# A change to a kernel

A Trainium2 kernel in Tile. Each change is traced through the code before it is run; then its result is given, and at the end why.

## The inputs

From the reference program:

~~~python
D_MODEL = 1024
BATCH = 1
SEQ = 2048
DEPTH = 1
DEC_BATCH = 8
DEC_SEQ = 4
PAST_LEN = 2048
PAGE_SIZE = 128
ATT_HEAD_DIM = 64
ATT_HEADS = (D_MODEL // 2) // ATT_HEAD_DIM
ATT_KV_HEADS = ATT_HEADS // 4
ATT_GROUP = ATT_HEADS // ATT_KV_HEADS
ATT_WIDTH = ATT_HEADS * ATT_HEAD_DIM
WINDOW = 128
NUM_BUCKETS = 32
MAX_DISTANCE = 128
HG_KEY = 128
HG_VAL = 128
HG_HEADS = (D_MODEL // 2) // HG_VAL
HG_WIDTH = HG_HEADS * HG_VAL
HG_FDIM = HG_HEADS * HG_KEY
HG_CHUNK = 64
MIX_WIDTH = ATT_WIDTH + HG_WIDTH
D_FF = ((8 * D_MODEL // 3 + 127) // 128) * 128
CONV_W = 3
RMS_EPS = 1e-6
SPLITS = (ATT_WIDTH, ATT_KV_HEADS * ATT_HEAD_DIM, ATT_KV_HEADS * ATT_HEAD_DIM,
          HG_FDIM, HG_FDIM, HG_WIDTH, HG_WIDTH)
PROJ_WIDTH = sum(SPLITS)
SPLIT_IDX = [sum(SPLITS[:i + 1]) for i in range(len(SPLITS) - 1)]
kernel_name = 'hymba_swa_sink_hgrn2_convffn_step'
_first_inputs = setup_inputs
_narrow_inputs = setup_inputs
~~~

The reference program's inputs, by name, type and shape:

~~~text
x_prompt: float32 [1, 2048, 1024]
x_sample: float32 [8, 4, 1024]
cache_k_win: float32 [1, 8, 128, 2, 64]
cache_v_win: float32 [1, 8, 128, 2, 64]
state_hgrn: float32 [1, 8, 4, 128, 128]
state_conv: float32 [1, 8, 2, 2816]
norm1_g: float32 [1, 1024]
w_in: float32 [1, 1024, 2816]
attn_sinks: float32 [1, 8]
rel_bias: float32 [32, 8]
lb_gamma: float32 [2, 512]
attn_out_g: float32 [1, 512]
hg_out_g: float32 [1, 512]
w_out: float32 [1, 1024, 1024]
norm2_g: float32 [1, 1024]
w_ffn_in: float32 [1, 1024, 5632]
conv_w: float32 [1, 3, 2816]
conv_b: float32 [1, 2816]
w_ffn_out: float32 [1, 2816, 1024]
final_g: float32 [1024]
~~~

## The kernel

This version passes the check below. Parts that the changes do not touch are left out, as marked.

~~~python
from contextlib import ExitStack
import numpy as np
import concourse.bass as bass
import concourse.tile as tile
from concourse import mybir
from concourse._compat import with_exitstack
F32 = mybir.dt.float32
F32R = mybir.dt.float32r
I32 = mybir.dt.int32
U8 = mybir.dt.uint8
BF16 = mybir.dt.bfloat16
AF = mybir.ActivationFunctionType
ALU = mybir.AluOpType
AX = mybir.AxisListType
P = 128
SEQ = 2048
NS = 32
KT = 8
NH = 4
DFF = 2816
NFF = DFF // P
EPS = 1e-6
NEG = -1.0e30
LEVELS = (64, 32, 16, 8, 4, 2)
GROUPS = (2,) * 11
# ... lines 26 to 35 stand in the diff
TQ = [512, 512, 512, 544]
BLK = [[(0, 512)]] * 3 + [[(0, 272), (272, 272)]]
V_N1, V_N2, V_NF, V_AG, V_HG, V_LB, V_CW, V_CB, V_SK, V_SR = 0, 8, 16, 24, 28, 32, 40, 106, 128, 136
V_N = 137
C_ID, C_M1 = 0, 128
C_N = 144
ENG = {mybir.EngineType.PE, mybir.EngineType.DVE, mybir.EngineType.Activation}
@with_exitstack
def hybrid_step(ctx, tc, ins, outs):
    nc = tc.nc
    act = nc.scalar.activation
    dve = nc.vector
    cst = ctx.enter_context(tc.tile_pool(name="cst", bufs=1))
    wp = ctx.enter_context(tc.tile_pool(name="wp", bufs=2))
    xp = ctx.enter_context(tc.tile_pool(name="xp", bufs=1))
    sp = ctx.enter_context(tc.tile_pool(name="sp", bufs=1))
    pg = ctx.enter_context(tc.tile_pool(name="pg", bufs=1, space=bass.MemoryType.PSUM))
    pm = ctx.enter_context(tc.tile_pool(name="pm", bufs=1, space=bass.MemoryType.PSUM))
    dp = ctx.enter_context(tc.tile_pool(name="dp", bufs=1, space=bass.MemoryType.DRAM))
    NX, NA, NB, NL = 50, 8, 7, 4
    NRAW, NPAIR = 2, 3
    def xx(shape, name, dt=F32):
        return xp.tile(shape, dt, tag="xx", name=name, bufs=NX)
    def ta(shape, name, dt=F32):
        return xp.tile(shape, dt, tag="ta", name=name, bufs=NA)
    def tb(shape, name, dt=F32):
        return xp.tile(shape, dt, tag="tb", name=name, bufs=NB)
    def ld(shape, name, dt=F32):
        return xp.tile(shape, dt, tag="ld", name=name, bufs=NL)
    def gbank(shape, name):
        return pg.tile(shape, F32, tag="g", name=name, bufs=2)
    def sbank(shape, name):
        return mbank(shape, name)
    def obank(shape, name):
        return pm.tile(shape, F32, tag="o", name=name, bufs=2)
    def mbank(shape, name):
        return pm.tile(shape, F32, tag="m", name=name, bufs=4)
    ctx.enter_context(tc.manual_schedule(engines=ENG))
    def small(shape, name, bufs=4):
        return sp.tile(shape, F32, tag="s_" + name, name=name, bufs=bufs)
    def hilo(src, hi, lo):
        act(hi, src, AF.Copy)
        dve.tensor_tensor(out=lo, in0=src, in1=hi.bitcast(F32), op=ALU.subtract)
    order = []
# ... lines 80 to 87 stand in the diff
    wnext = {"load": 0, "split": 0, "take": 0, "done": 0}
    def load_weights(upto):
        while wnext["load"] < min(upto, wnext["split"] - len(halves) + NRAW, len(order)):
            i = wnext["load"]
            name, u, n = order[i]
            raws[i] = wp.tile([P, 1024], F32, tag="raw", name=f"wr{i}", bufs=NRAW)
            nc.sync.dma_start(raws[i][:, :n], ins[name][u])
            wnext["load"] += 1
    def split_lo():
        while halves:
            _, raw, hi, lo = halves.pop(0)
            dve.tensor_tensor(out=lo, in0=raw, in1=hi.bitcast(F32), op=ALU.subtract)
    def prefetch(upto):
        load_weights(len(order))
        while wnext["split"] < min(upto, wnext["done"] + NPAIR, len(order)):
            i = wnext["split"]
            n = order[i][2]
            if i not in raws:
                split_lo()
                load_weights(len(order))
            hi = wp.tile([P, 1024], F32R, tag="hl", name=f"wh{i}", bufs=2 * NPAIR)
            lo = wp.tile([P, 1024], F32R, tag="hl", name=f"wl{i}", bufs=2 * NPAIR)
            raw = raws.pop(i)
            act(hi[:, :n], raw[:, :n], AF.Copy)
            halves.append((i, raw[:, :n], hi[:, :n], lo[:, :n]))
            wtiles[i] = (hi, lo)
            wnext["split"] += 1
        load_weights(len(order))
    halves = []
    def take(name, u, width, first=True):
# ... lines 118 to 138 left out
    lanes = {"a": [], "h": [], "n": []}
# ... lines 140 to 159 left out
    def drain(*names):
        n = 0
        while any(lanes[x] for x in names):
            n += 1
            for x in names:
                step(x)
        if n > 1:
            drained.append((names, n))
    drained = []
    def apart(*gens):
        gens = list(gens)
        while gens:
            gens = [g for g in gens if next(g, "end") != "end"]
            step("a")
            step("h")
    vec = cst.tile([P, V_N], F32, tag="vec", name="vec")
# ... lines 176 to 178 left out
    ident = con[:, C_ID:C_ID + P]
# ... lines 180 to 218 left out
    def norm_hilo(q, key, get, n, goff, dim, dst, per=2, inplace=False):
        r = rms_rstd(sum_squares(accs.pop((key, q))), q, dim, f"{key}{q}")
        yield
        pend = None
        for k in range(n + 1):
            if k < n:
                x = get(k)
                h = x if inplace else tb([P, TQ[q]], f"h_{key}{q}")
                dve.scalar_tensor_tensor(out=h, in0=x, scalar=vec[:, goff + k:goff + k + 1], in1=r,
                                         op0=ALU.mult, op1=ALU.mult)
                hi = xx([P, TQ[q]], f"hi_{key}{q}_{k}_", F32R)
                act(hi, h, AF.Copy)
            if pend is not None:
                h0, hi0 = pend
                lo = xx([P, TQ[q]], f"lo_{key}{q}_{k - 1}_", F32R)
                dve.tensor_tensor(out=lo, in0=h0, in1=hi0.bitcast(F32), op=ALU.subtract)
                dst[0].append(hi0)
                dst[1].append(lo)
            pend = (h, hi)
            if k % per == per - 1 and k < n - 1:
                yield
    xn = {}
    xraw = {}
    def load_x(q, k, alloc=ld):
        t = alloc([P, TQ[q]], f"xr{q}_{k}_")
        nc.sync.dma_start(t, ins[f"x{q}"][:, k, :])
        return t
    def norm1_sum(q):
        if q == 0:
            xraw[0] = [load_x(q, k, xx) for k in range(KT)]
            return squares(q, "n1", xraw[0].__getitem__, KT)
        return squares(q, "n1", lambda k: load_x(q, k), KT, name="n1 " if q == 2 else "n1")
    def norm1(q):
# ... lines 252 to 260 stand in the diff
    lmask = cst.tile([P, 64 * 7], U8, tag="lmask", name="lmask")
    nc.sync.dma_start(lmask, ins["lmask"])
    one_b = xx([32, 392], "one_b")
    nc.sync.dma_start(one_b, ins["one_b"])
    msk_b = xx([8, 384], "msk_b")
    nc.sync.dma_start(msk_b, ins["msk_b"])
    anti = xx([P, P], "anti")
    nc.sync.dma_start(anti, ins["anti"])
    scr = dp.tile([8, 384], F32, tag="scr", name="scr")
    bias = []
    def build_bias():
        rps = mbank([8, 384], "rps")
        nc.tensor.matmul(rps, lhsT=one_b[:, 384:392], rhs=one_b[:, :384], start=True, stop=True)
        rsb = xx([8, 384], "rsb")
        dve.tensor_tensor(out=rsb, in0=rps, in1=msk_b, op=ALU.add)
        nc.sync.dma_start(scr, rsb)
        hks = []
        for h2 in range(4):
            hk = xx([P, 2, 256], "hk")
            s0 = scr[0:1, 0:256]
            nc.sync.dma_start(hk, bass.AP(tensor=s0.tensor, offset=s0.offset + 2 * h2 * 384,
                                          ap=[[1, P], [384, 2], [1, 256]]))
            hks.append(hk)
        yield
        yield
        for h2 in range(4):
            bps = mbank([P, 2, 256], "bps")
            nc.tensor.matmul(bps.rearrange("p a b -> p (a b)"), lhsT=anti, rhs=hks[h2].rearrange("p a b -> p (a b)"),
                             start=True, stop=True)
            bt = cst.tile([P, 2, 256], F32, tag=f"bias{h2}", name=f"bias{h2}")
# ... lines 291 to 293 left out
    def bias_sample():
        bias_s = xx([P, 2, 160], "bias_s")
# ... lines 296 to 332 left out
    ctail = cst.tile([P, NFF, 2], F32, tag="ctail", name="ctail")
    nc.gpsimd.memset(ctail, 0.0)
    kprev = [None]
    vprev = [None]
# ... lines 337 to 341 left out
    def prod(q, name, u, w, src, pname, hook=pause):
        xh, xl = src
        for o, n in BLK[q]:
            ps = gbank([P, n], pname)
            gemm(ps, [(w[0][:, k, :], w[1][:, k, :], xh[k][:, o:o + n], xl[k][:, o:o + n]) for k in range(KT)],
                 hook if o == 0 else None)
            yield o, n, ps
    def att_proj(q):
        T = TQ[q]
        st = {}
        st["k"] = kh, kl = xx([P, T], f"kh{q}", F32R), xx([P, T], f"kl{q}", F32R)
        vt = st["vt"] = xx([P, T], f"vt{q}")
        st["kraw"] = sp.tile([P, P + NS], F32, tag="kraw", name="kraw", bufs=1) if q == 3 else None
        for u in range(6):
            if u == 2:
                drain("a")
                qo = st["qo"] = xp.tile([P, 4, T], F32, tag="qo", name=f"qo{q}", bufs=1)
            w = take("w_in", u, P)
            for o, n, ps in prod(q, "w_in", u, w, xn[q], "ga"):
                if u == 0:
                    hi, lo = kh[:, o:o + n], kl[:, o:o + n]
                    act(hi, ps, AF.Copy)
                    dve.tensor_tensor(out=lo, in0=ps, in1=hi.bitcast(F32), op=ALU.subtract)
                    if q == 3 and o > 0:
                        dve.tensor_copy(st["kraw"], ps[:, n - NS - P:n])
                elif u == 1:
                    act(vt[:, o:o + n], ps, AF.Copy)
                else:
                    act(qo[:, u - 2, o:o + n], ps, AF.Copy, scale=0.125)
            if u == 5:
                lanes["a"].append(attention(q, st))
            done()
            tick()
    def attention(q, st):
        (kh, kl), vt, qo = st["k"], st["vt"], st["qo"]
        kj = kprev[0]
        vp = []
        def pad_v(j):
            vtp = mbank([P, P], "vtp")
            nc.tensor.transpose(vtp, vt[:, j * P:(j + 1) * P], ident)
            v = xx([P, 8, 64], "vpad", F32R)
            nc.gpsimd.memset(v.bitcast(F32), 0.0)
            src = vtp.rearrange("p (a d) -> p a d", a=2)
            act(v[:, 0:4:3, :], src, AF.Copy)
            dve.tensor_tensor(out=v[:, 4:8:3, :], in0=src, in1=v[:, 0:4:3, :].bitcast(F32), op=ALU.subtract)
            vp.append(v)
        if kj is not None:
            for t, s in zip(kj, (kh, kl)):
                dve.tensor_copy(t[:, P:256], s[:, 0:P].bitcast(F32))
        vlast = vprev[0]
        qhl = {}
        def split_q(j):
            qh, ql = tb([P, 4, P], "qh", F32R), tb([P, 4, P], "ql", F32R)
            hilo(qo[:, :, j * P:(j + 1) * P], qh, ql)
            qhl[j] = (qh, ql)
        split_q(0)
        pad_v(0)
        yield
        def scores(j, kv):
            has = not (q == 0 and j == 0)
            nk = 256 if has else P
            if j == 0:
                kc = kj if has else (kh[:, 0:P], kl[:, 0:P])
            else:
                kc = (kh[:, (j - 1) * P:(j + 1) * P], kl[:, (j - 1) * P:(j + 1) * P])
            vb = [vlast if j == 0 else vp[j - 1], vp[j]] if has else [vp[j]]
            qh, ql = qhl[j]
            r = slice(64 * kv, 64 * kv + 64)
            mx = small([P, 4], "mx")
            ngm = small([P, 4], "ngm")
            den = small([P, 4], "den")
            es = small([P, 4], "es")
            sink = vec[:, V_SK + 4 * kv:V_SK + 4 * kv + 4]
            pt = []
            for hp in range(2):
                sps_ = sbank([P, 2, nk], "sps")
                for c2 in range(2):
                    c = 2 * hp + c2
                    for i, (a, b) in enumerate(((qh, kc[0]), (qh, kc[1]), (ql, kc[0]))):
                        nc.tensor.matmul(sps_[:, c2, :], lhsT=a[r, c, :], rhs=b[r, :],
                                         start=(i == 0), stop=(i == 2))
                p_ = ta([P, 2, nk], "pp")
                h0 = 4 * kv + 2 * hp
                for c2 in range(2):
                    c = 2 * hp + c2
                    dve.tensor_tensor_reduce(out=p_[:, c2, :], in0=sps_[:, c2, :],
                                             in1=bias[h0 // 2][:, c2, 256 - nk:256], scale=1.0,
                                             scalar=sink[:, c:c + 1], op0=ALU.add, op1=ALU.max,
                                             accum_out=mx[:, c:c + 1])
                pt.append(p_)
            dve.tensor_scalar(out=ngm, in0=mx, scalar1=-1.0, scalar2=None, op0=ALU.mult)
            dve.tensor_tensor(out=es, in0=sink, in1=mx, op=ALU.subtract)
            act(es, es, AF.Exp)
            for c in range(4):
                act(pt[c // 2][:, c % 2, :], pt[c // 2][:, c % 2, :], AF.Exp, bias=ngm[:, c:c + 1],
                    accum_out=den[:, c:c + 1])
            return j, kv, pt, vb, nk, den, es
        def scale(u):
            j, kv, pt, vb, nk, den, es = u
            dve.tensor_tensor(out=den, in0=den, in1=es, op=ALU.add)
            dve.reciprocal(den, den)
            for c in range(4):
                dve.tensor_scalar(out=pt[c // 2][:, c % 2, :], in0=pt[c // 2][:, c % 2, :],
                                  scalar1=den[:, c:c + 1], scalar2=None, op0=ALU.mult)
            return j, kv, pt, vb, nk
        opsd = {}
        def flip(u, kb):
# ... lines 449 to 454 left out
            act(th, tp, AF.Copy)
            dve.tensor_tensor(out=tl, in0=tp, in1=th.bitcast(F32), op=ALU.subtract)
            return u, kb, th, tl
        def values(f):
            (j, kv, pt, vb, nk), kb, th, tl = f
            last = nk // P - 1
            if kv == 0 and kb == 0:
                opsd[j] = obank([P, 4, P], "ops")
            ops = opsd[j].rearrange("p a d -> p (a d)")
            vf = vb[kb].rearrange("p a d -> p (a d)")
            vh, vl = vf[:, P * kv:P * kv + P], vf[:, 256 + P * kv:256 + P * kv + P]
            for i, (a, b) in enumerate(((vh, th), (vh, tl), (vl, th))):
                nc.tensor.matmul(ops, lhsT=a, rhs=b.rearrange("p a d -> p (a d)"),
                                 start=(kv == 0 and kb == 0 and i == 0), stop=(kv == 1 and kb == last and i == 2))
            if kv == 1 and kb == last:
                act(qo[:, :, j * P:(j + 1) * P], opsd.pop(j), AF.Copy)
        prev = None
        pend = None
        for j in range(4):
            for kv in range(2):
                if pend is not None:
                    values(pend)
                if prev is not None:
                    pend = flip(prev, 0)
                cur = scores(j, kv)
                yield
                if pend is not None:
                    values(pend)
                    pend = flip(prev, 1) if prev[4] > P else None
                prev = scale(cur)
                if kv == 1 and j < 3:
                    split_q(j + 1)
                    pad_v(j + 1)
                yield
        values(pend)
        pend = flip(prev, 0)
        if q < 3:
            kprev[0] = tuple(sp.tile([P, 256], F32R, tag="kj", name=f"kj{q}", bufs=2) for _ in range(2))
            for t, s in zip(kprev[0], (kh, kl)):
                dve.tensor_copy(t[:, 0:P], s[:, 384:512].bitcast(F32))
            vprev[0] = sp.tile([P, 8, 64], F32R, tag="vlast", name="vlast", bufs=1)
            dve.tensor_copy(vprev[0], vp[3].bitcast(F32))
        yield
        values(pend)
        pend = flip(prev, 1)
        yield
        values(pend)
# ... lines 502 to 508 stand in the diff
            acc = add_square(acc, qo[:, c, :], "an")
        acc = sum_squares(acc)
        yield
        r = rms_rstd(acc, q, 512, f"an{q}")
        yield
        for c in range(4):
            t = xx([P, TQ[q]], f"mix{q}_{c}")
            dve.scalar_tensor_tensor(out=t, in0=qo[:, c, :], scalar=vec[:, V_AG + c:V_AG + c + 1], in1=r,
                                     op0=ALU.mult, op1=ALU.mult)
            mixt[q, c] = t
            ready.add((q, c))
    def attention_sample(qo, kraw, vt, bias_s):
        nc.sync.dma_start(outs["nkp"], kraw[:, 0:P])
        nc.sync.dma_start(outs["nvp"], vt[:, 384:512])
# ... lines 523 to 537 stand in the diff
            nc.sync.dma_start(outs["nvc"][:, 4 * z:4 * z + 4, :], cv[z][4:P, :, :])
        vps = mbank([NS, P], "vps")
# ... lines 540 to 546 stand in the diff
                lq = qbd[:, 4 * z + b].rearrange("p t v c -> p (t v c)")
# ... lines 548 to 580 stand in the diff
                dve.tensor_copy(qo[r, c, 512:544].rearrange("p (b t) -> p b t", t=4), ops[r, :, :, kv, c])
    def val_proj(q):
        xh, xl = xn[q]
        vh = [xx([P, 512], f"vh{q}{j}") for j in range(4)]
        if q == 3:
            vh.append(xx([NS, 512], "vhs"))
        for g in range(2):
            ws = [take("w_in", 6 + 2 * g + kh, 256, kh == 0) for kh in range(2)]
            for j, v in enumerate(vh):
                m = P if j < 4 else NS
                c = slice(j * P, j * P + m)
                ps = gbank([m, 256], "gv")
                gemm(ps, [(xh[k][:, c], xl[k][:, c], ws[k // 4][0][:, k % 4, :], ws[k // 4][1][:, k % 4, :])
                          for k in range(KT)])
                act(v[:, 256 * g:256 * g + 256], ps, AF.Copy)
                if j == len(vh) - 1:
# ... lines 597 to 601 left out
        vhs[q] = vh
    def bview(t, b, w=512):
        return t[:, :w].rearrange("p (n two b) -> p n two b", two=2, b=b)
    def head_proj(q, h):
        T = TQ[q]
        sg = xx([P, T], "sg")
        qs = xx([P, T], "qs")
        w = take("w_in", 10 + 2 * h, P)
        for o, n, ps in prod(q, "w_in", 0, w, xn[q], "gf"):
# ... lines 611 to 614 left out
        for o, n, ps in prod(q, "w_in", 0, w, xn[q], "gq"):
# ... lines 616 to 644 left out
    def hgrn(q, h, sg, qs):
        T = TQ[q]
        vh = vhs[q]
        lbc, oml, nml = lbt[:, 0, h:h + 1], lbt[:, 1, h:h + 1], lbt[:, 2, h:h + 1]
        cb = xx([P, T], "cb")
        act(cb, sg, AF.Ln, scale=oml, bias=lbc)
# ... lines 651 to 655 left out
        kk = sg
        dve.tensor_scalar(out=kk, in0=sg, scalar1=nml, scalar2=oml, op0=ALU.mult, op1=ALU.add)
        qfs = None
        if q == 3:
            qfs = small([P, 16], "qfs", 2)
            dve.tensor_copy(qfs, qf[:, 256:272])
        A = xx([P, 4, P], "amat")
# ... lines 663 to 665 left out
        def level(b):
            e = ta([P, 512], "lev")
            ev, cv_, qv, kv_ = bview(e, b), bview(cb, b), bview(qs, b), bview(kk, b)
# ... lines 669 to 673 left out
        def level2(b):
            ev, qv, kv_ = bview(lev[b], b), bview(qs, b), bview(kk, b)
            dve.tensor_tensor(out=ev[:, :, 1, :], in0=ev[:, :, 1, :], in1=qv[:, :, 1, :], op=ALU.mult)
            dve.tensor_tensor(out=ev[:, :, 0, :], in0=ev[:, :, 0, :], in1=kv_[:, :, 0, :], op=ALU.mult)
        def pairs(b):
# ... lines 679 to 688 left out
            dve.copy_predicated(out=A.rearrange("p c (n two b) -> p c n two b", two=2, b=b)[:, :, :, 1, :],
# ... lines 690 to 693 left out
        yield
        for b in LEVELS[1:]:
# ... lines 696 to 699 left out
            yield
        pairs(4)
        level2(2)
        cb4 = cb[:, :512].rearrange("p (c t) -> p c t", t=P)
        ke = ta([P, T], "ke")
        dve.tensor_tensor(out=ke[:, :512].rearrange("p (c t) -> p c t", t=P), in0=cb4[:, :, P - 1:P].to_broadcast([P, 4, P]),
                          in1=cb4, op=ALU.subtract)
        if q == 3:
            cs8 = cb[:, 512:544].rearrange("p (b t) -> p b t", t=4)
            dve.tensor_tensor(out=ke[:, 512:544].rearrange("p (b t) -> p b t", t=4),
                              in0=cs8[:, :, 3:4].to_broadcast([P, 8, 4]), in1=cs8, op=ALU.subtract)
        act(ke, ke, AF.Exp)
        ebl = small([P, 12], "ebl")
        act(ebl[:, 0:4], cb4[:, :, P - 1], AF.Exp)
        if q == 3:
            act(ebl[:, 4:12], cs8[:, :, 3], AF.Exp)
        lvs = None
        if q == 3:
# ... lines 718 to 729 stand in the diff
        dve.copy_predicated(out=A, mask=ident.bitcast(I32).unsqueeze(1).to_broadcast([P, 4, P]), data=ps)
        yield
        ktp = mbank([P, 4, P], "ktp")
        for c in range(4):
# ... lines 734 to 745 stand in the diff
        for c in range(4):
            nc.tensor.matmul(ups[:, c, :], lhsT=kt[:, c, :], rhs=vh[c][:, hv], start=True, stop=True)
        ss = [state[h]]
        sm = ta([P, 3, P], "smid")
        for c in range(4):
            S = ss[-1]
            Sn = sm[:, c, :] if c < 3 else sp.tile([P, P], F32, tag="S", name=f"S{h}", bufs=5)
            if S is None:
                dve.tensor_copy(Sn, ups[:, c, :])
            else:
# ... lines 756 to 761 stand in the diff
            nc.tensor.matmul(ops[:, c, :], lhsT=vh[c][:, hv], rhs=A[:, c, :], start=True, stop=ss[c] is None)
            if ss[c] is not None:
                nc.tensor.matmul(ops[:, c, :], lhsT=ss[c], rhs=qe[:, c * P:(c + 1) * P], start=False, stop=True)
        osq = tb([P, T], "osq")
        act(osq[:, :512], ops.rearrange("p c t -> p (c t)"), AF.Square)
# ... lines 767 to 773 stand in the diff
        r = rms_rstd(osq, q, 128, f"hn{q}{h}", pcs)
        yield
        def get(t):
            dve.tensor_tensor(out=t[:, :512], in0=ops.rearrange("p c t -> p (c t)"), in1=r[:, :512], op=ALU.mult)
# ... lines 778 to 814 stand in the diff
            for b in range(4):
# ... lines 816 to 822 stand in the diff
        val_proj(q)
        if q == 0:
            lanes["n"].append(build_bias())
        head_proj(q, 0)
        head_proj(q, 1)
        att_proj(q)
        if ahead is not None:
            lanes["n"].append(norm1_sum(ahead))
        head_proj(q, 2)
# ... lines 832 to 842 stand in the diff
        mh, ml = mhl[q] = ([], [])
        pend = None
        for k in MIX_ORDER + (None,):
            if k is not None:
                t = mixt.pop((q, k))
                mh.append(xx([P, TQ[q]], f"mh{q}{k}", F32R))
                act(mh[-1], t, AF.Copy)
            if pend is not None:
                t0, h0 = pend
                ml.append(xx([P, TQ[q]], f"ml{q}", F32R))
                dve.tensor_tensor(out=ml[-1], in0=t0, in1=h0.bitcast(F32), op=ALU.subtract)
            pend = (t, mh[-1])
            if len(ml) % 2 == 1:
                yield
    def mixer_out(q):
        t = []
        acc = None
        for u in range(KT):
            xr = ld([P, TQ[q]], f"xo{q}_{u}")
            nc.sync.dma_start(xr, ins[f"x{q}"][:, u, :])
            t.append(xx([P, TQ[q]], f"x1_{q}{u}"))
            w = take("w_out", u, P)
            for o, n, ps in prod(q, "w_out", u, w, mhl[q], "go"):
                dve.tensor_tensor(out=t[u][:, o:o + n], in0=xr[:, o:o + n], in1=ps, op=ALU.add)
            acc = add_square(acc, t[u], "n2")
            done()
            tick()
        sum_squares(acc)
        del mhl[q]
        x1[q] = t
        accs["n2", q] = acc
    x2 = {}
# ... lines 875 to 921 stand in the diff
        return ys
    fi = [0]
    def ffn_out(qs, gi, ys, sums=False):
        G = len(ys)
        for v in range(4):
            wh, wl = take(f"w_fo{gi}", v, 256)
            for qi, q in enumerate(qs):
                for u2 in range(2):
                    f = slice(u2 * P, u2 * P + P)
                    for o, n in BLK[q]:
                        fi[0] += 1
                        ps = (mbank, mbank, obank)[fi[0] % 3]([P, n], "fpo")
                        gemm(ps, [(wh[:, j, f], wl[:, j, f], ys[j][qi][0][:, o:o + n], ys[j][qi][1][:, o:o + n])
# ... lines 935 to 940 stand in the diff
            tick()
    def final(q):
        x = x1[q]
        r = rms_rstd(sum_squares(accs.pop(("nf", q))), q, 1024, f"fin{q}")
        yield
        for k in range(KT):
            dve.scalar_tensor_tensor(out=x[k], in0=x[k], scalar=vec[:, V_NF + k:V_NF + k + 1], in1=r,
                                     op0=ALU.mult, op1=ALU.mult)
            nc.sync.dma_start(outs[f"y{q}"][:, k, :], x[k])
            if k % 2 == 1:
                yield
    def until(q):
        while any((q, k) not in ready for k in range(KT)):
# ... lines 954 to 987 stand in the diff
            ffn_out(qs, *pend, sums=True)
            drain("n")
            lanes["n"] += [final(q) for q in qs]
        else:
            for i, q in enumerate(qs):
                ffn_out((q,), pend[0], [y[i:i + 1] for y in pend[1]], sums=True)
# ... lines 994 to 1000 stand in the diff
    n = np.maximum(n, 0)
    nf = np.maximum(n, 1).astype(np.float32)
    large = 16 + (np.log(nf / np.float32(16)) / np.float32(np.log(8.0)) * np.float32(16)).astype(np.int32)
    return np.where(n < 16, n, np.minimum(large, 31))
def _constants():
    con = np.zeros((P, C_N), np.float32)
    con[:, C_ID:C_ID + P] = np.eye(P)
# ... lines 1008 to 1026 left out
    bm = np.zeros((NS, 8), np.float32)
    bm[np.arange(NS), np.arange(NS) // 4] = 1
    return con, lm, onehot.astype(np.float32), msk, sel, bm, np.ascontiguousarray(np.eye(P, dtype=np.float32)[::-1])
# ... lines 1030 to 1032 left out
def _layout(i):
# ... lines 1034 to 1039 left out
    qa = [np.concatenate([w[:, 64 * c:64 * c + 64], w[:, 256 + 64 * c:320 + 64 * c]], 1) for c in range(4)]
# ... lines 1041 to 1055 left out
    a["w_out"] = np.stack([_tile_k(wo[:, P * u:P * u + P]) for u in range(KT)])
# ... lines 1057 to 1064 left out
    for gi, G in enumerate(GROUPS):
# ... lines 1066 to 1069 left out
    sink = i["attn_sinks"][0]
# ... lines 1071 to 1080 left out
    ck = i["cache_k_win"][0].reshape(8, P, P)
    cv = i["cache_v_win"][0].reshape(8, P, P)
# ... lines 1083 to 1087 left out
OUTS = {
# ... lines 1089 to 1107 left out
def kernel(**inputs):
# ... lines 1109 to 1112 left out
    ins = {n: nc.dram_tensor("in_" + n, a.shape, mybir.dt.from_np(a.dtype), kind="ExternalInput").ap()
           for n, a in arrays.items()}
    outs = {n: nc.dram_tensor("out_" + n, s, F32, kind="ExternalOutput").ap() for n, s in OUTS.items()}
# ... lines 1116 to 1121 left out
~~~

## The check

Each version is built for the chip and then run in the instruction-level simulator with its race detector on. The run must end, and the outputs must be finite and agree with the reference within bounds. A version can fail by a data race, a semaphore race, a deadlock, NaN or inf, wrong values, a read of memory that it has not written, or a refusal by the build. The simulator fills memory that was never written with NaN and refuses most reads of bytes that still belong to an earlier tile. Tile gives a tile its slot at its first write; tiles of one tag take their slots in the order in which the code first writes them, while other ready work may be reordered; a deadlock over slots is found when the kernel is built.

## Change 1, to the kernel above

~~~diff
--- before.py
+++ after.py
@@ -26,10 +26,9 @@
 A_ORDER = (6, 7, 8, 9, 10, 11, 12, 13, 0, 1, 2, 3, 4, 5, 14, 15, 16, 17, 18, 19, 20, 21)
 MIX_ORDER = (4, 5, 0, 1, 2, 3, 6, 7)
 F_ORDER = []
-for _g in range(NFF // 2):
+for _g in range(1, NFF // 2):
     F_ORDER += [("w_fi", 4 * _g, 1024), ("w_fi", 4 * _g + 1, 1024)]
-    if _g:
-        F_ORDER += [(f"w_fo{_g - 1}", _v, 512) for _v in range(4)]
+    F_ORDER += [(f"w_fo{_g - 1}", _v, 512) for _v in range(4)]
     F_ORDER += [("w_fi", 4 * _g + 2, 1024), ("w_fi", 4 * _g + 3, 1024)]
 F_LAST = [(f"w_fo{NFF // 2 - 1}", _v, 512) for _v in range(4)]
 XTRA = 544
@@ -80,8 +79,9 @@
     for half in range(2):
         for q in (2 * half, 2 * half + 1):
             order += [("w_in", u, 1024) for u in A_ORDER]
-        for q in (2 * half, 2 * half + 1):
-            order += [("w_out", u, 1024) for u in range(KT)]
+        first = [("w_fi", u, 1024) for u in range(4)]
+        order += [("w_out", u, 1024) for u in range(KT)] + first[:2]
+        order += [("w_out", u, 1024) for u in range(KT)] + first[2:] + first
         order += F_ORDER + F_LAST * (1 + half)
     wtiles = {}
     raws = {}
@@ -252,9 +252,11 @@
         xn[q] = ([], [])
         get = xraw[q].__getitem__ if q == 0 else lambda k: load_x(q, k)
         return norm_hilo(q, "n1", get, KT, V_N1, 1024, xn[q], inplace=True)
+    nc.scalar.preload_act_table_set("natural_log_exp_and_others")
     lanes["n"].append(norm1_sum(0))
+    drain("n")
     prefetch(2)
-    drain("n")
+    split_lo()
     lanes["n"].append(norm1(0))
     drain("n")
     xraw.clear()
@@ -502,7 +504,8 @@
         yield
         if q == 3:
             bias_s = bias_sample()
-            attention_sample(qo, st["kraw"], vt, bias_s)
+            yield
+            yield from attention_sample(qo, st["kraw"], vt, bias_s)
             yield
         acc = None
         for c in range(4):
@@ -523,15 +526,14 @@
         nc.sync.dma_start(outs["nks"], kraw[:, P:P + NS])
         nc.sync.dma_start(outs["nvs"], vt[:, 512:544])
         qbd = xx([P, 8, 4, 2, 4], "qbd")
-        dve.memset(qbd, 0.0)
+        nc.gpsimd.memset(qbd, 0.0)
         for kv in range(2):
             r = slice(64 * kv, 64 * kv + 64)
             dve.tensor_copy(qbd[r, :, :, kv, :], qo[r, :, 512:544].rearrange("p c (b t) -> p b t c", t=4))
-        ck = [None, None]
-        cv = [None, None]
+        ck, cv = [], []
         for z in range(2):
-            ck[z] = ld([P, 4, P], "ck")
-            cv[z] = ld([P, 4, P], "cv")
+            ck.append(ld([P, 4, P], "ck"))
+            cv.append(ld([P, 4, P], "cv"))
             nc.sync.dma_start(ck[z], ins["ck"][:, 4 * z:4 * z + 4, :])
             nc.sync.dma_start(cv[z], ins["cv"][:, 4 * z:4 * z + 4, :])
             nc.sync.dma_start(outs["nkc"][:, 4 * z:4 * z + 4, :], ck[z][:, :, 4:P])
@@ -540,7 +542,9 @@
         nc.tensor.transpose(vps, vt[:, 512:544], ident)
         vs = xx([NS, P], "vs")
         act(vs, vps, AF.Copy)
-        ops = obank([P, 8, 4, 2, 4], "opss")
+        yield
+        sink = vec[:, V_SR:V_SR + 1]
+        ps_ = []
         for z in range(2):
             sps_ = sbank([P, 160], "spss")
             for b in range(4):
@@ -548,33 +552,36 @@
                 nc.tensor.matmul(sps_[32 * b:32 * b + 32, 0:P], lhsT=lq, rhs=ck[z][:, b, :], start=True, stop=True)
                 nc.tensor.matmul(sps_[32 * b:32 * b + 32, P:160], lhsT=lq, rhs=kraw[:, P:P + NS], start=True, stop=True)
             p_ = xx([P, 160], "pps")
-            dve.tensor_tensor(out=p_, in0=sps_, in1=bias_s[:, z, :], op=ALU.add)
-            mx = small([P, 1], "mxs", 2)
-            sink = vec[:, V_SR:V_SR + 1]
-            dve.tensor_reduce(out=mx, in_=p_, axis=AX.X, op=ALU.max)
-            dve.tensor_tensor(out=mx, in0=mx, in1=sink, op=ALU.max)
-            ngm = small([P, 1], "ngms", 2)
+            mx, ngm, es, den = (small([P, 1], n, 2) for n in ("mxs", "ngms", "ess", "dens"))
+            dve.tensor_tensor_reduce(out=p_, in0=sps_, in1=bias_s[:, z, :], scale=1.0, scalar=sink,
+                                     op0=ALU.add, op1=ALU.max, accum_out=mx)
             dve.tensor_scalar(out=ngm, in0=mx, scalar1=-1.0, scalar2=None, op0=ALU.mult)
-            es = small([P, 1], "ess", 2)
-            den = small([P, 1], "dens", 2)
             dve.tensor_tensor(out=es, in0=sink, in1=mx, op=ALU.subtract)
             act(es, es, AF.Exp)
             act(p_, p_, AF.Exp, bias=ngm, accum_out=den)
+            ps_.append((p_, es, den))
+        yield
+        for p_, es, den in ps_:
             dve.tensor_tensor(out=den, in0=den, in1=es, op=ALU.add)
             dve.reciprocal(den, den)
             dve.tensor_scalar(out=p_, in0=p_, scalar1=den, scalar2=None, op0=ALU.mult)
-            t1 = mbank([P, P], "t1")
-            nc.tensor.transpose(t1, p_[:, 0:P], ident)
-            t2 = mbank([NS, P], "t2")
-            nc.tensor.transpose(t2, p_[:, P:160], ident)
-            s1 = xx([P, P], "s1")
-            s2 = xx([NS, P], "s2")
-            dve.tensor_copy(s1, t1)
-            dve.tensor_copy(s2, t2)
+        yield
+        pts = []
+        for p_, es, den in ps_:
+            t1 = mbank([P, 2, P], "t1")
+            nc.tensor.transpose(t1[:, 0, :], p_[:, 0:P], ident)
+            nc.tensor.transpose(t1[0:NS, 1, :], p_[:, P:160], ident)
+            s1 = xx([P, 2, P], "s1")
+            act(s1[:, 0, :], t1[:, 0, :], AF.Copy)
+            dve.tensor_copy(s1[0:NS, 1, :], t1[0:NS, 1, :])
+            pts.append(s1)
+        yield
+        ops = obank([P, 8, 4, 2, 4], "opss")
+        for z in range(2):
             for b in range(4):
                 o_ = ops[:, 4 * z + b].rearrange("p t v c -> p (t v c)")
-                nc.tensor.matmul(o_, lhsT=cv[z][:, b, :], rhs=s1[:, 32 * b:32 * b + 32], start=True, stop=False)
-                nc.tensor.matmul(o_, lhsT=vs, rhs=s2[:, 32 * b:32 * b + 32], start=False, stop=True)
+                nc.tensor.matmul(o_, lhsT=cv[z][:, b, :], rhs=pts[z][:, 0, 32 * b:32 * b + 32], start=True, stop=False)
+                nc.tensor.matmul(o_, lhsT=vs, rhs=pts[z][0:NS, 1, 32 * b:32 * b + 32], start=False, stop=True)
         for kv in range(2):
             r = slice(64 * kv, 64 * kv + 64)
             for c in range(4):
@@ -718,12 +725,16 @@
             lvs = small([P, NS], "levs", 2)
             ev, cv_ = bview(lvs, 2, NS), bview(cb[:, 512:544], 2, NS)
             dve.tensor_tensor(out=ev, in0=cv_, in1=cv_[:, :, 0:1, 1:2].to_broadcast([P, 8, 2, 2]), op=ALU.subtract)
+            act(ev[:, :, 1, :], ev[:, :, 1, :], AF.Exp)
+            act(ev[:, :, 0, :], ev[:, :, 0, :], AF.Exp, scale=-1.0)
         qe = cb
         act(qe, cb, AF.Exp)
         yield
         pairs(2)
         dve.tensor_tensor(out=ke, in0=ke, in1=kk, op=ALU.mult)
         dve.tensor_tensor(out=qe, in0=qe, in1=qs, op=ALU.mult)
+        smp = hgrn_sample(h, kk, qs, qfs, lvs, ke, qe, ebl, vh) if q == 3 else iter(())
+        next(smp, None)
         ps = mbank([P, 4, P], "lps0")
         for c in range(4):
             nc.tensor.matmul(ps[:, c, :], lhsT=kk[:, c * P:(c + 1) * P], rhs=qs[:, c * P:(c + 1) * P], start=True, stop=True)
@@ -734,12 +745,7 @@
             nc.tensor.transpose(ktp[:, c, :], ke[:, c * P:(c + 1) * P], ident)
         kt = tb([P, 4, P], "kt")
         act(kt, ktp, AF.Copy)
-        kts = None
-        if q == 3:
-            ktp = mbank([NS, P], "ktps")
-            nc.tensor.transpose(ktp, ke[:, 512:544], ident)
-            kts = ta([NS, P], "kts")
-            act(kts, ktp, AF.Copy)
+        next(smp, None)
         yield
         ups = mbank([P, 4, P], "ups")
         hv = slice(h * P, (h + 1) * P)
@@ -756,6 +762,7 @@
                 dve.scalar_tensor_tensor(out=Sn, in0=S, scalar=ebl[:, c:c + 1], in1=ups[:, c, :], op0=ALU.mult, op1=ALU.add)
             ss.append(Sn)
         state[h] = ss[-1]
+        next(smp, None)
         yield
         ops = obank([P, 4, P], "oph")
         for c in range(4):
@@ -767,7 +774,7 @@
         pcs = [(0, 512)]
         if q == 3:
             nc.sync.dma_start(outs["nsp"][:, h, :], state[h])
-            ops_s = hgrn_sample(h, kk, qs, qfs, lvs, kts, qe, ebl, vh[4])
+            ops_s = next(smp)
             act(osq[:, 512:544], ops_s, AF.Square)
             pcs.append((512, NS))
         yield
@@ -778,37 +785,47 @@
             if q == 3:
                 dve.tensor_tensor(out=t[:, 512:544], in0=ops_s, in1=r[:, 512:544], op=ALU.mult)
         gated(q, h, get)
-    def hgrn_sample(h, kk, qs, qfs, e, kt, qe, ebl, vs):
+        for _ in smp:
+            yield
+    def hgrn_sample(h, kk, qs, qfs, e, ke, qe, ebl, vh):
         w = slice(512, 544)
         hv = slice(h * P, (h + 1) * P)
+        vs = vh[4]
         ev = bview(e, 2, NS)
-        act(ev[:, :, 1, :], ev[:, :, 1, :], AF.Exp)
-        act(ev[:, :, 0, :], ev[:, :, 0, :], AF.Exp, scale=-1.0)
         dve.tensor_tensor(out=ev[:, :, 1, :], in0=ev[:, :, 1, :], in1=bview(qs[:, w], 2, NS)[:, :, 1, :], op=ALU.mult)
         dve.tensor_tensor(out=ev[:, :, 0, :], in0=ev[:, :, 0, :], in1=bview(kk[:, w], 2, NS)[:, :, 0, :], op=ALU.mult)
-        ps = mbank([NS, 64], "lpss")
+        yield
+        ps = mbank([NS, 192], "lpss")
         nc.tensor.matmul(ps[:, 0:16], lhsT=e, rhs=ev[:, :, 1, :], start=True, stop=True)
         nc.tensor.matmul(ps[:, 16:32], lhsT=kk[:, w], rhs=qfs, start=True, stop=True)
         nc.tensor.matmul(ps[:, 32:64], lhsT=kk[:, w], rhs=qs[:, w], start=True, stop=True)
+        nc.tensor.transpose(ps[:, 64:192], ke[:, w], ident)
         A = small([NS, NS], "amats", 1)
-        dve.memset(A, 0.0)
+        nc.gpsimd.memset(A, 0.0)
         dve.copy_predicated(out=bview(A, 2, NS)[:, :, 1, :], mask=lmask[0:NS, 320:336].rearrange("p (n b) -> p n b", b=2),
                             data=ps[:, 0:16].rearrange("p (n b) -> p n b", b=2))
         dve.copy_predicated(out=A[:, 1:NS:2], mask=lmask[0:NS, 384:400], data=ps[:, 16:32])
         dve.copy_predicated(out=A, mask=ident.bitcast(I32)[0:NS, 0:NS], data=ps[:, 32:64])
+        kt = ta([NS, P], "kts")
+        act(kt, ps[:, 64:192], AF.Copy)
+        yield
         s0 = [ld([P, 4, P], "s0") for _ in range(2)]
+        for z in range(2):
+            nc.sync.dma_start(s0[z], ins["st"][:, h, 4 * z:4 * z + 4, :])
+        yield
         ops_s = sbank([P, NS], "ophs")
         nc.tensor.matmul(ops_s, lhsT=vs[:, hv], rhs=A, start=True, stop=False)
         for z in range(2):
-            nc.sync.dma_start(s0[z], ins["st"][:, h, 4 * z:4 * z + 4, :])
             for b in range(4):
                 bb = 4 * z + b
                 nc.tensor.matmul(ops_s[:, 4 * bb:4 * bb + 4], lhsT=s0[z][:, b, :],
                                  rhs=qe[:, 512 + 4 * bb:516 + 4 * bb], start=False, stop=(bb == 7))
+        yield ops_s
         for z in range(2):
             vm = ta([NS, 4, P], "vm")
             dve.tensor_tensor(out=vm, in0=vs[:, hv].unsqueeze(1).to_broadcast([NS, 4, P]),
                               in1=bm[:, 4 * z:4 * z + 4].unsqueeze(2).to_broadcast([NS, 4, P]), op=ALU.mult)
+            yield
             ups = mbank([P, 4, P], "upss")
             nc.tensor.matmul(ups.rearrange("p b v -> p (b v)"), lhsT=kt, rhs=vm.rearrange("p b v -> p (b v)"),
                              start=True, stop=True)
@@ -816,7 +833,6 @@
                 dve.scalar_tensor_tensor(out=s0[z][:, b, :], in0=s0[z][:, b, :], scalar=ebl[:, 4 + 4 * z + b:5 + 4 * z + b],
                                          in1=ups[:, b, :], op0=ALU.mult, op1=ALU.add)
             nc.sync.dma_start(outs["nss"][:, h, 4 * z:4 * z + 4, :], s0[z])
-        return ops_s
     bm = cst.tile([NS, 8], F32, tag="bm", name="bm")
     nc.sync.dma_start(bm, ins["bm"])
     def mixer(q, ahead=None):
@@ -832,11 +848,9 @@
         head_proj(q, 3)
         for h in range(NH):
             gate_proj(q, h)
-            if h == NH - 2 and ahead is not None:
-                ahead = norm1(ahead)
-                next(ahead)
-        if ahead is not None:
-            apart(ahead)
+            if h == 1 and ahead is not None:
+                lanes["n"].append(norm1(ahead))
+        drain("n")
     x1 = {}
     mhl = {}
     def split_mix(q):
@@ -875,47 +889,49 @@
     def norm2(q):
         x2[q] = ([], [])
         return norm_hilo(q, "n2", x1[q].__getitem__, KT, V_N2, 1024, x2[q])
-    def ffn_in(qs, gi, gj, j, cst_s=None):
+    def ffn_in(q, gj, qi, yt, wa, wg, j):
+        tap = [vec[:, V_CW + 22 * i + j:V_CW + 22 * i + j + 1] for i in range(3)]
+        cb = vec[:, V_CB + j:V_CB + j + 1]
+        T = TQ[q]
+        a = tb([P, 514], "fa")
+        act(a[:, 0:2], ctail[:, j, :], AF.Copy)
+        parts = [(a[:, 0:512], a[:, 1:513], a[:, 2:514])]
+        if q == 3:
+            cs = cst_s[0]
+            asv = small([P, 8, 6], "fas", 2)
+            act(asv[:, :, 0:2], cs[:, j, :, :], AF.Copy)
+            parts.append((asv[:, :, 0:4], asv[:, :, 1:5], asv[:, :, 2:6]))
+        for o, n, ps in prod(q, "w_fi", 0, wa, x2[q], "fpa"):
+            m = min(n, 512 - o)
+            act(a[:, 2 + o:2 + o + m], ps[:, 0:m], AF.Copy)
+            if m < n:
+                act(asv[:, :, 2:6], ps[:, m:n].rearrange("p (b t) -> p b t", t=4), AF.Copy)
+        act(ctail[:, j, :], a[:, 512:514], AF.Copy)
+        if q == 3:
+            act(cs[:, j], asv[:, :, 4:6], AF.Copy)
+        s = tb([P, T], "fs")
+        outs_ = [s[:, 0:512], s[:, 512:T].rearrange("p (b t) -> p b t", t=4)]
+        for (a0, a1, a2), so in zip(parts, outs_):
+            act(so, a2, AF.Identity, scale=tap[2], bias=cb)
+            dve.scalar_tensor_tensor(out=so, in0=a1, scalar=tap[1], in1=so, op0=ALU.mult, op1=ALU.add)
+            dve.scalar_tensor_tensor(out=so, in0=a0, scalar=tap[0], in1=so, op0=ALU.mult, op1=ALU.add)
+        act(s, s, AF.Silu)
+        if gj == 0:
+            hi, lo = ta([P, T], "fyh", F32R), ta([P, T], "fyl", F32R)
+        else:
+            hi, lo = yt[:, 2 * qi, :T], yt[:, 2 * qi + 1, :T]
+        for o, n, ps in prod(q, "w_fi", 0, wg, x2[q], "fpg"):
+            dve.tensor_tensor(out=s[:, o:o + n], in0=s[:, o:o + n], in1=ps, op=ALU.mult)
+        hilo(s, hi, lo)
+        return hi, lo
+    def y_tile(gj, j, T):
+        return xp.tile([P, 4, T], F32R, tag="qo", name=f"yq{j}", bufs=1) if gj else None
+    def ffn_chunk(qs, gj, j, yt=None, qi0=0):
         wa = take("w_fi", 2 * j, P)
         wg = take("w_fi", 2 * j + 1, P, False)
-        tap = [vec[:, V_CW + 22 * i + j:V_CW + 22 * i + j + 1] for i in range(3)]
-        cb = vec[:, V_CB + j:V_CB + j + 1]
         ys = []
-        yt = xp.tile([P, 4, TQ[qs[1]]], F32R, tag="qo", name=f"yq{j}", bufs=1) if gj == 1 else None
         for qi, q in enumerate(qs):
-            if len(x2[q][0]) < KT:
-                drain("n")
-            T = TQ[q]
-            a = tb([P, 514], "fa")
-            act(a[:, 0:2], ctail[:, j, :], AF.Copy)
-            parts = [(a[:, 0:512], a[:, 1:513], a[:, 2:514])]
-            if q == 3:
-                asv = small([P, 8, 6], "fas", 2)
-                act(asv[:, :, 0:2], cst_s[:, j, :, :], AF.Copy)
-                parts.append((asv[:, :, 0:4], asv[:, :, 1:5], asv[:, :, 2:6]))
-            for o, n, ps in prod(q, "w_fi", 0, wa, x2[q], "fpa"):
-                m = min(n, 512 - o)
-                act(a[:, 2 + o:2 + o + m], ps[:, 0:m], AF.Copy)
-                if m < n:
-                    act(asv[:, :, 2:6], ps[:, m:n].rearrange("p (b t) -> p b t", t=4), AF.Copy)
-            act(ctail[:, j, :], a[:, 512:514], AF.Copy)
-            if q == 3:
-                act(cst_s[:, j], asv[:, :, 4:6], AF.Copy)
-            s = tb([P, T], "fs")
-            outs_ = [s[:, 0:512], s[:, 512:T].rearrange("p (b t) -> p b t", t=4)]
-            for (a0, a1, a2), so in zip(parts, outs_):
-                act(so, a2, AF.Identity, scale=tap[2], bias=cb)
-                dve.scalar_tensor_tensor(out=so, in0=a1, scalar=tap[1], in1=so, op0=ALU.mult, op1=ALU.add)
-                dve.scalar_tensor_tensor(out=so, in0=a0, scalar=tap[0], in1=so, op0=ALU.mult, op1=ALU.add)
-            act(s, s, AF.Silu)
-            if gj == 0:
-                hi, lo = ta([P, T], "fyh", F32R), ta([P, T], "fyl", F32R)
-            else:
-                hi, lo = yt[:, 2 * qi, :T], yt[:, 2 * qi + 1, :T]
-            for o, n, ps in prod(q, "w_fi", 0, wg, x2[q], "fpg"):
-                dve.tensor_tensor(out=s[:, o:o + n], in0=s[:, o:o + n], in1=ps, op=ALU.mult)
-            hilo(s, hi, lo)
-            ys.append((hi, lo))
+            ys.append(ffn_in(q, gj, qi0 + qi, yt, wa, wg, j))
             if qi == len(qs) - 1:
                 done()
             tick()
@@ -935,6 +951,7 @@
                                   for j in range(G)])
                         t = x1[q][2 * v + u2][:, o:o + n]
                         dve.tensor_tensor(out=t, in0=t, in1=ps, op=ALU.add)
+                        split_lo()
                     if sums:
                         accs["nf", q] = add_square(accs.get(("nf", q)), x1[q][2 * v + u2], "nf")
             done()
@@ -954,34 +971,40 @@
             drained.append("mix")
             step("a")
             step("h")
-    cst_s = None
+    cst_s = [None]
+    last = NFF // 2 - 1
     for half in range(2):
         qa, qb = 2 * half, 2 * half + 1
+        qs = (qa, qb)
         mixer(qa, qb)
         mixer(qb)
         until(qa)
         apart(split_mix(qa))
         mixer_out(qa)
-        lanes["n"].append(norm2(qa))
+        apart(norm2(qa))
+        y0 = ffn_chunk((qa,), 0, 0)
         until(qb)
-        drain("n")
+        drain("a", "h")
+        if half == 1:
+            cst_s[0] = cst.tile([P, NFF, 8, 2], F32, tag="bias0", name="cst_s")
+            nc.sync.dma_start(cst_s[0], ins["conv_s"])
         apart(split_mix(qb))
         mixer_out(qb)
         lanes["n"].append(norm2(qb))
-        if half == 1:
-            cst_s = cst.tile([P, NFF, 8, 2], F32, tag="bias0", name="cst_s")
-            nc.sync.dma_start(cst_s, ins["conv_s"])
-        qs = (qa, qb)
-        pend = None
-        last = NFF // 2 - 1
-        for gi in range(last + 1):
-            ys = [ffn_in(qs, gi, 0, 2 * gi, cst_s)]
-            if pend is not None:
-                ffn_out(qs, *pend)
+        yt = y_tile(1, 1, TQ[qb])
+        y1 = ffn_chunk((qa,), 1, 1, yt)
+        drain("n")
+        y0 += ffn_chunk((qb,), 0, 0)
+        y1 += ffn_chunk((qb,), 1, 1, yt, 1)
+        pend = (0, [y0, y1])
+        for gi in range(1, last + 1):
+            ys = [ffn_chunk(qs, 0, 2 * gi)]
+            ffn_out(qs, *pend)
             if gi == last and half == 0:
                 lanes["n"].append(norm1_sum(2))
-            ys.append(ffn_in(qs, gi, 1, 2 * gi + 1, cst_s))
+            ys.append(ffn_chunk(qs, 1, 2 * gi + 1, y_tile(1, 2 * gi + 1, TQ[qb])))
             pend = (gi, ys)
+        nc.scalar.preload_act_table_set("natural_log_exp_and_others")
         if half == 0:
             drain("n")
             lanes["n"].append(norm1(2))
@@ -994,7 +1017,7 @@
                 lanes["n"].append(final(q))
     drain("n")
     nc.sync.dma_start(outs["ncp"], ctail)
-    nc.sync.dma_start(outs["ncs"], cst_s)
+    nc.sync.dma_start(outs["ncs"], cst_s[0])
     if drained:
         print("drained", drained)
 def _buckets(n):
~~~

### Trace

**Step 1. The hunks in order.**
- `F_ORDER` starts at group 1. `order` gains the `first` entries around the `w_out` blocks.
- The start gains a table preload and `split_lo()`, with `drain("n")` moved before `prefetch(2)`.
- `attention_sample` becomes a generator. It touches `qbd`, `ck`/`cv` (tag `ld`, 4 slots), `t1` (tag `m`), `s1` (`xx`), `opss` (`o`) and `tensor_tensor_reduce`.
- `hgrn_sample` becomes a generator. `lpss` grows to [32,192], `kts` moves into it, and `s0` (`ld`) lives across yields.
- `mixer` queues `norm1(ahead)` on lane `n` at h == 1.
- FFN: `ffn_in` is split per q, `y_tile` uses tag `qo`, `cst_s` becomes a list, and chunks 0 and 1 of `qa` are pulled forward.
- `ffn_out` gains `split_lo()`.

**Step 2. Does each take meet the right weight?** After `w_out` of qa, `order` holds w_fi 0,1, and `ffn_chunk((qa,),0,0)` takes 0 and 1. After `w_out` of qb come 2,3,0,1,2,3. The code runs qa j=1 (2,3), qb j=0 (0,1), qb j=1 (2,3). `F_ORDER` for _g=1 is 4,5, w_fo0, 6,7. The code for gi=1 is `ffn_chunk(qs,0,2)` (4,5), `ffn_out(qs,0,...)`, then j=3 (6,7). For _g=10 it is 40,41, w_fo9, 42,43, then `F_LAST`. The sequences agree entry by entry.

**Step 3. Is the convolution tail carried in order?** `ctail[:, j]` is read and rewritten by qa, then by qb, for each j. Chunk 0 runs qa before qb and chunk 1 does the same, so each j keeps its sequence. In half 1 only q = 3 reads `cst_s[0]`. That is loaded before `split_mix(3)`, hence before any q = 3 chunk. Its slot `bias0` is last read by attention, and `drain("a", "h")` stands in front of the load.

**Step 4. FFN slots.** `y0` takes two `ta` tiles for qa and two for qb. Group 1's first chunk takes four more, making 8, which equals `NA`. `ffn_out` of group 0 then releases four. `yq1` takes the single `qo` slot after attention of qb has drained. `yq3` is first written in the chunk after `ffn_out(qs, *pend)` has read `yq1`. The order is acyclic.

**Step 5. Does early norm2 overflow `xx` (50)?** During `mixer_out(qb)` the held tiles are x1[qa] 8, x2[qa] 16, mhl 16 and x1[qb] up to 8, making 48. Later both x1 and both x2 hold 16 + 32 = 48. While lanes of qb still run, 8 + 16 = 24 are held after `norm2(qa)`. At least 24 (mhl 16, x1 8) were held at the end of `mixer_out(qa)`, so this peak does not rise.

**Step 6. norm1 on the lane.** Its hi/lo tiles can now be written while xn[qa] still serves gates 2 and 3. Approximate `xx` load: 16 for xn, 4 vh, 3 for k and v, up to 8 sg/qs, some gate tiles, 2 for cb and A of each running head, and 4 vpad. A norm step adds up to five. The number of steps per gate stands in omitted lines, as does `gate_proj`; the total cannot be formed. By then heads 0 and 1 are partly retired, which gives room. No printed line shows an overflow.

**Step 7. `ld` across yields.** `ck`/`cv` fill all four slots. The `ck` slots end with the scores in the next part, while the `cv` slots last until `opss`, three parts later. `s0` takes two slots for several steps. Question: can `xo2_u` in `mixer_out(2)` find cv, cv, s0, s0 all held? Its add on VectorE would then wait for releases that need later VectorE work, which would close a cycle. That needs the sample part of attention, one head's s0 interval and a `w_out` iteration to coincide. The cadence of `tick`, `pause` and `step` is in the omitted lines 118 to 159. The possibility stays open. With only `a` and `h` in play, s0 can reuse the two ck slots. The scores come in the next `a` step, ahead of `ops_s` if both lanes step together, so there is no cycle there.

**Step 8. `hgrn_sample` hand-shake.** The first `next` does the products, the second `lpss` and `kts`, the third the s0 loads. The fourth returns `ops_s` at `yield ops_s`, matching `ops_s = next(smp)`. `for _ in smp` finishes the state update. For q < 3, `iter(())` with a default of None is harmless. The exps on `lvs` come before its first product. `ke[:, w]` is multiplied by `kk` before the transpose. `qe = cb` is overwritten only after `ev` has read `cb`, in VectorE and ScalarE order tracked by Tile.

**Step 9. PSUM flags.** `lpss` packs three matmuls and a transpose at disjoint columns 0:64 and 64:192, 768 bytes, in one bank. Each is a single-shot write, so clearing the bits loses nothing. The Trainium skill's PSUM page states that `first_mm` clears bits and not data. The same holds for `t1[:,0,:]` and `t1[0:NS,1,:]`. In `opss` each start/stop pair closes before the next column group opens.

**Step 10. Unwritten bytes.** `s1[32:128, 1, :]` is never written. The only reader is `pts[z][0:NS, 1, ...]`, so none is read. In `qbd`, the gpsimd memset precedes the two `tensor_copy` writes, and Tile orders that overlap across engines. `A` has one buffer with a gpsimd memset into SBUF, which the engine may do.

**Step 11. The fused max.** `tensor_tensor_reduce` seeded with `scalar=sink` gives max(sink, row max), the old two-step value. It has one PSUM input and one SBUF input, and `scores` uses the same form. `mxs`, `ngms`, `ess` and `dens` have 2 buffers for z = 0, 1, both held to `scale`, which fits exactly.

**Step 12. Weight halves.** `split_lo()` empties `halves`, and a call on an empty list does nothing. Extra calls write lo earlier and never after the matmul that needs it. At the start, `prefetch(2)` then `split_lo()` writes both lo tiles before the first product.

**Step 13. Weighing.** Values, orders and flags all close. The table preload call cannot be judged from the printed lines. The riskiest new access is the `ld` tiles that live across yields. The line that limits the danger is the scores matmul reading `ck[z]`, which returns two slots before s0 is consumed. A slot deadlock remains possible only under a particular lane alignment that the printed lines do not establish. The forecast is a pass, with deadlock as the main alternative.

Verdict before the run: it passes the check (chance of passing: 66 in 100).

### Result

The version deadlocked.

~~~text
DeadlockException: Deadlock detected!
Tile cst_s_15365 (needed by I-15366, InstDMACopy from kernel.py::990) is waiting for a slot of tag 'bias0' of pool 'cst' (bufs=1); all of that tag's slots are held by bias0_514.
Tile xo2_0_14154 (needed by I-14155, InstDMACopy from kernel.py::876) is waiting for a slot of tag 'ld' of pool 'xp' (bufs=4); all of that tag's slots are held by s0_13985, s0_13986, s0_14150, s0_14151.
Tile amats_15157 (needed by I-15158, InstMemset from kernel.py::804) is waiting for a slot of tag 's_amats' of pool 'sp' (bufs=1); all of that tag's slots are held by amats_14092.
Tile wr200_14313 (needed by I-14314, InstDMACopy from kernel.py::94) is waiting for a slot of tag 'raw' of pool 'wp' (bufs=2); all of that tag's slots are held by wr198_13758, wr199_14229.
Tile oph_14240 (needed by I-14241, InstMatmult from kernel.py::769) is waiting for a slot of tag 'o' of pool 'pm' (bufs=2); all of that tag's slots are held by oph_14057, ops_14101.
If the tiles on a line above must be live at the same time, raise bufs= for their tag or give some of them another tag.
  line 1139, in kernel: with tile.TileContext(nc) as tc:
~~~

## Trying a fix

Step 7 weighed `ld` with cv, cv, s0, s0; the message shows four s0 tiles, two from each of two heads in flight. `xo2_0_14154` finds all 4 slots held. The change loads s0 in one part of `hgrn_sample`, reads it in the next and updates it only after `yield ops_s`. The first head's update therefore stands behind the add in `mixer_out`, which waits for `xo2_0`, in VectorE's fixed order. The lines for `cst_s`, `amats`, `wr200` and `oph_14240` likely follow from that stop. The repair must let each s0 pair end in the part that takes it; two more slots would still leave the hold open-ended and need space. `ck` and `cv` have the same slip in `attention_sample`: four slots across yields. They are loaded where they are read.

~~~diff
--- before.py
+++ after.py
@@ -532,11 +532,4 @@
             dve.tensor_copy(qbd[r, :, :, kv, :], qo[r, :, 512:544].rearrange("p c (b t) -> p b t c", t=4))
         ck, cv = [], []
-        for z in range(2):
-            ck.append(ld([P, 4, P], "ck"))
-            cv.append(ld([P, 4, P], "cv"))
-            nc.sync.dma_start(ck[z], ins["ck"][:, 4 * z:4 * z + 4, :])
-            nc.sync.dma_start(cv[z], ins["cv"][:, 4 * z:4 * z + 4, :])
-            nc.sync.dma_start(outs["nkc"][:, 4 * z:4 * z + 4, :], ck[z][:, :, 4:P])
-            nc.sync.dma_start(outs["nvc"][:, 4 * z:4 * z + 4, :], cv[z][4:P, :, :])
         vps = mbank([NS, P], "vps")
         nc.tensor.transpose(vps, vt[:, 512:544], ident)
@@ -547,4 +540,7 @@
         ps_ = []
         for z in range(2):
+            ck.append(ld([P, 4, P], "ck"))
+            nc.sync.dma_start(ck[z], ins["ck"][:, 4 * z:4 * z + 4, :])
+            nc.sync.dma_start(outs["nkc"][:, 4 * z:4 * z + 4, :], ck[z][:, :, 4:P])
             sps_ = sbank([P, 160], "spss")
             for b in range(4):
@@ -579,4 +575,7 @@
         ops = obank([P, 8, 4, 2, 4], "opss")
         for z in range(2):
+            cv.append(ld([P, 4, P], "cv"))
+            nc.sync.dma_start(cv[z], ins["cv"][:, 4 * z:4 * z + 4, :])
+            nc.sync.dma_start(outs["nvc"][:, 4 * z:4 * z + 4, :], cv[z][4:P, :, :])
             for b in range(4):
                 o_ = ops[:, 4 * z + b].rearrange("p t v c -> p (t v c)")
@@ -763,5 +762,4 @@
             ss.append(Sn)
         state[h] = ss[-1]
-        next(smp, None)
         yield
         ops = obank([P, 4, P], "oph")
@@ -813,5 +811,4 @@
         for z in range(2):
             nc.sync.dma_start(s0[z], ins["st"][:, h, 4 * z:4 * z + 4, :])
-        yield
         ops_s = sbank([P, NS], "ophs")
         nc.tensor.matmul(ops_s, lhsT=vs[:, hv], rhs=A, start=True, stop=False)
@@ -821,10 +818,8 @@
                 nc.tensor.matmul(ops_s[:, 4 * bb:4 * bb + 4], lhsT=s0[z][:, b, :],
                                  rhs=qe[:, 512 + 4 * bb:516 + 4 * bb], start=False, stop=(bb == 7))
-        yield ops_s
         for z in range(2):
             vm = ta([NS, 4, P], "vm")
             dve.tensor_tensor(out=vm, in0=vs[:, hv].unsqueeze(1).to_broadcast([NS, 4, P]),
                               in1=bm[:, 4 * z:4 * z + 4].unsqueeze(2).to_broadcast([NS, 4, P]), op=ALU.mult)
-            yield
             ups = mbank([P, 4, P], "upss")
             nc.tensor.matmul(ups.rearrange("p b v -> p (b v)"), lhsT=kt, rhs=vm.rearrange("p b v -> p (b v)"),
@@ -834,4 +829,5 @@
                                          in1=ups[:, b, :], op0=ALU.mult, op1=ALU.add)
             nc.sync.dma_start(outs["nss"][:, h, 4 * z:4 * z + 4, :], s0[z])
+        yield ops_s
     bm = cst.tile([NS, 8], F32, tag="bm", name="bm")
     nc.sync.dma_start(bm, ins["bm"])
~~~

Each s0, ck and cv tile now ends in the part that takes it, so a later `ld` tile waits only for work that stands earlier on the engines. The generator still gives `ops_s` at its next call, since one call and one yield go together. No space is added. Open risks are `amats` with one buffer across parts and `ta`, where `y0` holds two slots while lanes run; the omitted stepping decides both. A pass is somewhat more likely than not. Chance of passing: 64 in 100.

The patched version passed the check.

The run confirms that the check finds no deadlock; the patched version was not run on a chip. The patch cures the fault and gives up the early `s0` and cache loads and the spread state update. The `ck` and `cv` hunks were not tested alone. "waits only for work that stands earlier" is too broad: `norm1` still keeps an `x` tile across a `yield`. `amats` has one buffer and still lives from one part of `hgrn_sample` to the next; the build found no cycle through it, so it remains a place to watch, not a shown fault. "The repair must let each s0 pair end in the part that takes it" is also stronger than what was shown: a tag of its own for `s0` was not tried.

## Why change 1 failed

The rule comes from the message and the code: on an engine that `manual_schedule(engines=ENG)` keeps in written order, a tile's slot must not depend on a release written behind the instruction that waits for that tile. Before the change, `hgrn_sample` loaded, used and stored `s0` in one call without a yield. No other user of `ld` could come between the load and the last update, however many heads were in flight.

On a chip. The build stops while the instructions are being ordered, so no program exists and nothing reaches a chip.

The trace in hindsight. Step 7 found the right tag and the right victim but counted the wrong holders. It considered "cv, cv, s0, s0" and ended with "so there is no cycle there", without counting a second head's pair. Step 13 then named `ck[z]` returning its slots as the line that limits the danger, although no `ck` or `cv` tile held a slot at the failure.

Printed hints of overlapping heads were `small([P, NS], "levs", 2)` and `small([P, 16], "qfs", 2)`. Twice two tiles is already `NL`, and `mixer_out` asks for one more.

Step 3 closed `bias0` with `drain("a", "h")`. That fixes the written order, but the slot is released only if the attention readers can be scheduled, and here they could not. Step 4 also counted `ta` only in the FFN, leaving out that the early `y0` pair is held while the qb lanes use `ta`; the patched version keeps that and passes. Step 11 said that `mxs` and `ngms` are held to the scaling part; their last readers are the `es` subtraction and the `Exp` in the scores part, and only `ess` and `dens` live across the yield. Two buffers suffice either way.

To carry over. When a straight-line helper becomes a generator, count each tile that lives across a yield, times the instances that may overlap, plus what the interleaved caller requests from the same tag. On an engine kept in written order, check that the release does not stand behind the caller's use of the tile it is waiting for.
